# A change to a kernel

A Trainium2 kernel in Tile for eight cores. Each change is traced through the code before it is run; then its result is given, and at the end why.

## The inputs

From the reference program:

~~~python
D_MODEL = 1024
BATCH = 1
SEQ = 128
DEPTH = 1
DEC_BATCH = 1
DEC_SEQ = 128
PAST_LEN = 128
GRID_W = 64
N_HEADS = 8
HEAD_K = D_MODEL // N_HEADS
HEAD_V = D_MODEL // N_HEADS
HGRN_K = N_HEADS * HEAD_K
HGRN_V = N_HEADS * HEAD_V
CHUNK = 16
CONV_DIM = D_MODEL // 2
CONV_WIDTH = 31
N_EXPERTS = 64
N_GROUPS = 8
TOPK_GROUPS = 4
TOP_K = 8
EXPERT_FF = 256
SHARED_FF = 256
ROUTED_SCALE = 2.5
N_MOD = 6
EPS = 1e-6
IN_COLS = 3 * HGRN_K + 2 * HGRN_V + 2 * CONV_DIM + 2 * D_MODEL
kernel_name = 'hybrid_hgrn2_conformer_moe_prefix_diffusion'
_drawn_inputs = setup_float32
def setup_float32(seed: int = 0) -> dict:
    key = jax.random.key(0)
    ks = jax.random.split(key, 32)
    def nrm(k, shape, scale):
        return jax.random.normal(k, shape, jnp.float32) * scale
    d = D_MODEL
    return {
        'x_prompt': nrm(ks[0], (BATCH, SEQ, d), 1.0),
        'x_sample': nrm(ks[1], (DEC_BATCH, DEC_SEQ, d), 1.0),
        'state_hgrn': nrm(ks[2], (DEC_BATCH, DEPTH, 2, N_HEADS, HEAD_K, HEAD_V), 0.3),
        'c': nrm(ks[3], (DEC_BATCH, d), 1.0),
        'c_ctx': nrm(ks[4], (d,), 1.0),
        'w_ada': nrm(ks[5], (DEPTH, d, N_MOD * d), 0.5 * d ** -0.5),
        'b_ada': nrm(ks[6], (DEPTH, N_MOD * d), 0.02),
        'norm1_g': 1.0 + nrm(ks[7], (DEPTH, d), 0.02),
        'w_in': nrm(ks[8], (DEPTH, d, IN_COLS), d ** -0.5),
        'hgrn_lb_logits': nrm(ks[9], (DEPTH, 2, HGRN_K), 0.5),
        'hgrn_norm_g': 1.0 + nrm(ks[10], (DEPTH, HGRN_V), 0.02),
        'w_proj_hgrn': nrm(ks[11], (DEPTH, HGRN_V, d), HGRN_V ** -0.5),
        'conv_dw_w': nrm(ks[12], (DEPTH, CONV_WIDTH, CONV_DIM), CONV_WIDTH ** -0.5),
        'conv_dw_b': nrm(ks[13], (DEPTH, CONV_DIM), 0.02),
        'conv_norm_g': 1.0 + nrm(ks[14], (DEPTH, CONV_DIM), 0.02),
        'conv_norm_b': nrm(ks[15], (DEPTH, CONV_DIM), 0.02),
        'w_proj_conv': nrm(ks[16], (DEPTH, CONV_DIM, d), CONV_DIM ** -0.5),
        'w_out': nrm(ks[17], (DEPTH, d, d), d ** -0.5),
        'norm2_g': 1.0 + nrm(ks[18], (DEPTH, d), 0.02),
        'w_router': nrm(ks[19], (DEPTH, d, N_EXPERTS), d ** -0.5),
        'router_bias': nrm(ks[20], (DEPTH, N_EXPERTS), 0.01),
        'w_expert_gate_up': nrm(ks[21], (DEPTH, N_EXPERTS, d, 2 * EXPERT_FF), d ** -0.5),
        'w_expert_down': nrm(ks[22], (DEPTH, N_EXPERTS, EXPERT_FF, d), EXPERT_FF ** -0.5),
        'w_shared_gate_up': nrm(ks[23], (DEPTH, d, 2 * SHARED_FF), d ** -0.5),
        'w_shared_down': nrm(ks[24], (DEPTH, SHARED_FF, d), SHARED_FF ** -0.5),
        'final_norm_g': 1.0 + nrm(ks[25], (d,), 0.02),
    }
def setup_float32(seed=0):
    import zlib
    import numpy as np
    out = dict(_drawn_inputs(seed))
    spreads = {}
    factors = {'state_hgrn': 8.0,
     'norm1_g': 2.875,
     'hgrn_norm_g': 6.231,
     'conv_dw_b': 19.177,
     'conv_norm_g': 29.614,
     'conv_norm_b': 37.912,
     'final_norm_g': 7.965,
     'norm2_g': 4.464,
     'router_bias': 3.184}
    for name, (base, spread) in spreads.items():
        noise = np.random.default_rng([zlib.crc32(name.encode()), seed]).standard_normal(out[name].shape)
        drawn = base * np.exp(spread * noise) if base else spread * noise
        out[name] = jnp.asarray(drawn.astype(out[name].dtype))
    for name, factor in factors.items():
        out[name] = (out[name] * factor).astype(out[name].dtype)
    return out
def setup_inputs():
    return {k: jnp.asarray(v).astype(jnp.bfloat16) for k, v in setup_float32(0).items()}
~~~

## The kernel

This version passes the check below. Parts that the changes do not touch are left out, as marked.

~~~python
import numpy as np
import ml_dtypes
from concourse import mybir
import concourse.bass as bass
BF = mybir.dt.bfloat16
F32 = mybir.dt.float32
U16 = mybir.dt.uint16
AX = mybir.AxisListType
ET = mybir.EngineType
AF = mybir.ActivationFunctionType
OP = mybir.AluOpType
ALL = ("core_a", "core_b", "hbm")
GROUPS = [list(range(8))]
EPS = 1e-6
NL = 7
def input_shard_spec():
    return {
        "w_expert_gate_up": (None, ALL, None, None),
        "w_expert_down": (None, ALL, None, None),
            "state_hgrn": (None, None, None, ALL, None, None),
    }
def _decay_tables():
    j = np.arange(128)[:, None]
    t = np.arange(128)[None, :]
    masks = np.zeros((128, NL, 2, 128), np.uint16)
    for lv in range(NL):
        h = 1 << lv
        same = (j // (2 * h)) == (t // (2 * h))
        cross = ((j // h) % 2) != ((t // h) % 2)
        masks[:, lv] = ((same & cross).astype(np.uint16))[:, None, :]
    tri = np.concatenate([j <= t, j < np.arange(129)[None, :], j > t, j < t], axis=1).astype(np.float32)
    return tri, masks
def kernel(tc, ins, outs):
# ... lines 34 to 37 left out
    eye = np.eye(128, dtype=np.float32)
    cst_d = nc.inline_tensor(np.concatenate([eye, tri_np], axis=1).astype(bf), name="cst_tab")
    msk_d = nc.inline_tensor(masks_np.reshape(128, NL * 256), name="cst_msk")
    def mm(out, lhsT, rhs, start, stop):
        return nc.tensor.matmul(out, lhsT=lhsT, rhs=rhs, start=start, stop=stop)
    streams = []
    def gather(dst, src, pat, kind="repeat"):
        streams.append(0)
        stream = f"x{len(streams)}"
        with tc.collective(replica_groups=GROUPS, shared_outs=[dst], sems=1, stream=stream) as cc:
            (r,) = cc.sems
            inc = cc.remote_dma_broadcast_einops(dst, src, remote_sem=r, **{kind: pat})
            cc.wait_inc(r, inc, acquire=[dst])
    dep = mybir.DependencyInfo(mybir.DependencyClass.Sync, mybir.DependencyReason.DATA)
    V, A, P = nc.vector, nc.scalar, nc.gpsimd
    with (
        tc.sbuf_pool(name="wts", bufs=1) as wp,
        tc.sbuf_pool(name="act", bufs=1) as sp,
        tc.tile_pool(name="dr", bufs=1, space=bass.MemoryType.DRAM) as dp,
    ):
# ... lines 58 to 60 left out
        def load(out, in_, depth=4, after=None):
            d = nc.sync.dma_start(out=out, in_=in_)
            if len(sync_loads) >= depth:
                tc.add_manual_dep(d.ins, sync_loads[-depth].ins.name, dep, reason="pace")
            if after is not None:
                tc.add_manual_dep(d.ins, after.ins.name, dep, reason="gate")
            sync_loads.append(d)
            return d
        order = tc.manual_schedule(engines={ET.PE, ET.Activation, ET.DVE})
        order.__enter__()
        c2 = s1.tile([128, 2, 8], BF, name="c2")
        x = s1.tile([128, 2, 1024], BF, tag="ycT", name="x")
        cst = wp.tile([128, 641], BF, name="cst")
        prow = s1.tile([32, 128], BF, name="prow")
# ... lines 75 to 78 left out
        nc.scalar.dma_start(out=x[:, 1, :], in_=ins["x_sample"][0])
        nc.scalar.dma_start(out=cst[:, 0:128], in_=cst_d[:, 0:128])
        nc.scalar.dma_start(out=c2[:, 0, :], in_=ins["c_ctx"].rearrange("(p k) -> p k", p=128))
        prow2 = s1.tile([32, 128], BF, name="prow2")
        V.memset(prow2[:], 0.0)
        crow = s1.tile([32, 4, 64], BF, name="crow")
        crow3 = s1.tile([1, 2, 64], BF, name="crow3")
        V.memset(crow[:], 0.0)
        crow2 = s1.tile([32, 64], BF, name="crow2")
        V.memset(crow2[:], 0.0)
        wa = wp.tile([128, 8, 6, 128], BF, tag="wa", name="wa")
        wa_src = ins["w_ada"][0].rearrange("(p k) c -> p k c", p=128)
        def load_wa(m, **kw):
            load(wa[:, :, m, :], wa_src[:, :, bass.ds(pid * 128 + 1024 * m, 128)], **kw)
        wi = wp.tile([128, 8, 8, 128], BF, tag="wi", name="wi")
        wi_src = ins["w_in"][0].rearrange("(k p) c -> p k c", p=128)
        def load_wi(s, off, **kw):
            load(wi[:, :, s, :], wi_src[:, :, bass.ds(pid * 128 + off, 128)], **kw)
        load_wa(1, depth=99)
        nc.sync.dma_start(out=prow[0:6, :],
                          in_=ins["b_ada"][0].rearrange("(m c) -> m c", m=6)[:, bass.ds(pid * 128, 128)])
        nc.sync.dma_start(out=prow[6:7, :], in_=ins["norm1_g"][:, bass.ds(pid * 128, 128)])
        load_wa(0, depth=99)
        nc.gpsimd.dma_start(out=crow[1:16, 0, :], in_=ins["conv_dw_w"][0][1:30:2, bass.ds(pid * 64, 64)])
        nc.gpsimd.dma_start(out=crow[0:16, 1, :], in_=ins["conv_dw_w"][0][0:31:2, bass.ds(pid * 64, 64)])
# ... lines 104 to 112 left out
        nc.gpsimd.dma_start(out=prow2[2:10, :], in_=ins["final_norm_g"].rearrange("(k p) -> k p", k=8))
        load_wi(0, 2048, depth=3)
        load_wi(1, 3072, depth=3)
        ident = cst[:, 0:128]
        onesF = wp.tile([128, 128], F32, name="onesF")
        V.memset(onesF[:], 1.0)
        onesB = wp.tile([128, 128], BF, name="onesB")
        V.memset(onesB[:], 1.0)
        wmr = wp.tile([128, 512], BF, name="wmr")
        V.memset(wmr[:], 0.0)
        epsc = wp.tile([128, 1], F32, name="epsc")
        V.memset(epsc[:], EPS)
        upad = s1.tile([128, 2, 2, 80], BF, name="upad")
        V.memset(upad[:], 0.0)
        identF = wp.tile([128, 128], F32, name="identF")
        with tc.psum_pool(name="ps1", bufs=7) as pp:
            def bank(shape=(128, 512), dt=F32):
                return pp.tile(list(shape), dt, tag="mm", name="mm")
            def sigmoid(out, z, shape):
                zc = s1.tile(shape, F32, tag="sg_zc", name="sg_zc", bufs=2)
                V.tensor_scalar(zc[:], z, -40.0, None, op0=OP.max)
                A.activation(zc[:], zc[:], AF.Exp, scale=-1.0)
                A.activation(zc[:], zc[:], AF.Ln, bias=1.0)
                A.activation(out, zc[:], AF.Exp, scale=-1.0)
            def hilo(dst, f, eng=None):
                A.activation(dst[:, 0], f, AF.Copy)
                (eng or V).tensor_tensor(dst[:, 1], f, dst[:, 0], op=OP.subtract)
            def warm(n):
                pw = bank((128, 512))
                for i in range(n):
                    mm(pw[:], wmr[:, 0:128], wmr[:], True, True)
            def gather_parts(parts):
                streams.append(0)
                with tc.collective(replica_groups=GROUPS, shared_outs=[d for d, _ in parts], sems=len(parts),
                                   stream=f"x{len(streams)}") as cc:
                    incs = [cc.remote_dma_broadcast_einops(d, f, remote_sem=r, repeat="R p f -> S p R f")
                            for (d, f), r in zip(parts, cc.sems)]
                    for (d, _), r, inc in zip(parts, cc.sems, incs):
                        cc.wait_inc(r, inc, acquire=[d])
            def gather_hilo(snd, tag_h, tag_l, name, np_=128):
                dst = [s1.tile([np_, 8, 256], BF, tag=t, name=f"{name}{i}") for i, t in enumerate((tag_h, tag_l))]
                streams.append(0)
                with tc.collective(replica_groups=GROUPS, shared_outs=[d[:] for d in dst], sems=2,
                                   stream=f"x{len(streams)}") as cc:
                    incs = [cc.remote_dma_broadcast_einops(dst[i][:], snd[:, i], remote_sem=cc.sems[i],
                                                           repeat="R p f -> S p R f") for i in range(2)]
                    for i in range(2):
                        cc.wait_inc(cc.sems[i], incs[i], acquire=[dst[i][:]])
                return dst
            ss = s1.tile([128, 2], F32, name="ss")
            sqs = s1.tile([128, 1024], F32, tag="e0", name="sqs")
            A.activation(sqs[:], x[:, 0, :], AF.Square, accum_out=ss[:, 0:1])
            sc_e = s1.tile([128, 2, 8], F32, name="sc_e")
            scf = s1.tile([128, 2, 8], F32, name="scf")
            scb = s1.tile([128, 8, 2, 2], BF, name="scb")
            V.tensor_copy(identF[:], ident)
            V.tensor_scalar(sc_e[:], c2[:], -80.0, None, op0=OP.max)
            A.activation(sc_e[:], sc_e[:], AF.Exp, scale=-1.0)
            V.tensor_scalar(sc_e[:], sc_e[:], 1.0, None, op0=OP.add)
            V.reciprocal(sc_e[:], sc_e[:])
            V.tensor_tensor(scf[:], c2[:], sc_e[:], op=OP.mult)
            scv = scb[:].rearrange("p k h s -> p h s k")
            V.tensor_copy(scv[:, 0], scf[:])
            V.tensor_tensor(scv[:, 1], scf[:], scv[:, 0], op=OP.subtract)
            sqs2 = s1.tile([128, 1024], F32, tag="e1", name="sqs2")
            A.activation(sqs2[:], x[:, 1, :], AF.Square, accum_out=ss[:, 1:2])
            rs = s1.tile([128, 2], F32, name="rs")
            A.activation(rs[:], ss[:], AF.Ln, scale=1.0 / 1024, bias=epsc[:])
            A.activation(rs[:], rs[:], AF.Exp, scale=-0.5)
            pt = bank((128, 32), BF)
            nc.tensor.transpose(pt[:], prow[:], ident[0:32, 0:32])
            par = s1.tile([128, 8], F32, name="par")
            mods = sp.tile([128, 6, 2], F32, name="mods")
            def ada_mm(m):
                pm = bank((128, 4))
                for k in range(8):
                    mm(pm[:], wa[:, k, m, :], scb[:, k].rearrange("p h s -> p (h s)"), k == 0, k == 7)
                return pm
            pls_ = s1.tile([128, 6, 2], F32, name="pls")
            def ada(m, pm=None):
                pm = ada_mm(m) if pm is None else pm
                V.tensor_scalar(pls_[:, m, :], pm[:, 2:4], par[:, m:m + 1], None, op0=OP.add)
                V.tensor_tensor(mods[:, m, :], pm[:, 0:2], pls_[:, m, :], op=OP.add)
            pm1 = ada_mm(1)
            xs = s1.tile([128, 2, 128], F32, tag="Q", name="xs", bufs=4)
            px = [bank((128, 128)) for s in range(2)]
            for s in range(2):
                V.tensor_scalar(xs[:, s, :], x[:, s, bass.ds(pid * 128, 128)], rs[:, s:s + 1], None, op0=OP.mult)
                nc.tensor.transpose(px[s][:], xs[:, s, :], identF[:])
            V.tensor_copy(par[:, 0:7], pt[:, 0:7])
            V.tensor_scalar(par[:, 7:8], par[:, 1:2], 1.0, None, op0=OP.add)
            g1 = s1.tile([128, 2], F32, name="g1")
            V.tensor_scalar(g1[:], pm1[:, 2:4], par[:, 7:8], None, op0=OP.add)
            V.tensor_tensor(g1[:], g1[:], pm1[:, 0:2], op=OP.add)
            V.tensor_scalar(g1[:], g1[:], par[:, 6:7], None, op0=OP.mult)
            ada(0)
            warm(8)
            hs = s1.tile([128, 2, 128], F32, tag="Q", name="hs", bufs=4)
            hTs = s1.tile([128, 2, 256], BF, tag="snd", name="hTs", bufs=2)
            for s in range(2):
                A.activation(hTs[:, 0, s * 128:(s + 1) * 128], px[s][:], AF.Identity,
                             scale=g1[:, s:s + 1], bias=mods[:, 0, s:s + 1])
            for s in (1, 0):
                V.tensor_scalar(hs[:, s, :], px[s][:], g1[:, s:s + 1], mods[:, 0, s:s + 1], op0=OP.mult, op1=OP.add)
            hsf = hs[:].rearrange("p s t -> p (s t)")
            V.tensor_tensor(hTs[:, 1], hsf, hTs[:, 0], op=OP.subtract)
            hT = gather_hilo(hTs, "hTh", "hTl", "hT")
            pt2 = bank((128, 32), BF)
            nc.tensor.transpose(pt2[:], prow2[:], ident[0:32, 0:32])
            par2 = sp.tile([128, 10], F32, name="par2")
            par_cp = V.tensor_copy(par2[:], pt2[:, 0:10])
            pct = bank((128, 2, 32), BF)
            for i in range(2):
                nc.tensor.transpose(pct[:, i, :], crow[:, 2 * i:2 * i + 2, :].rearrange("p a b -> p (a b)"),
                                    ident[0:32, 0:32])
            cwT = s1.tile([128, 2, 17], BF, name="cwT")
            V.tensor_copy(cwT[:], pct[:, :, 0:17])
            pc2 = bank((64, 32), BF)
            nc.tensor.transpose(pc2[:], crow2[:], ident[0:32, 0:32])
            cpar = s1.tile([64, 3], F32, name="cpar")
            V.tensor_copy(cpar[:], pc2[:, 0:3])
            ev2 = s1.tile([128, 64], BF, name="ev2")
            V.tensor_tensor(ev2[:], ident[:, 0:64], ident[:, 64:128], op=OP.add)
            dw = wp.tile([128, 17, 2, 64], BF, name="dw")
            def taps(eng, i):
                eng.tensor_tensor(dw[:, :, i, :], ev2[:].unsqueeze(1).to_broadcast([128, 17, 64]),
                                  cwT[:, i, :].unsqueeze(2).to_broadcast([128, 17, 64]), op=OP.mult)
            taps(P, 0)
            triF = s1.tile([128, 513], F32, name="triF")
            taps(V, 1)
            def zfm(dst, s, parts=(0, 1), ks=range(8)):
                for a in parts:
                    for k in ks:
                        mm(dst, wi[:, k, s, :], hT[a][:, k, :], k == 0 and a == 0, k == 7 and a == 1)
            lfF = s1.tile([128, 2, 256], F32, tag="t2a", name="lfF")
            lk = s1.tile([128, 2, 256], F32, tag="t2b", name="lk")
            v = s1.tile([128, 2, 128], F32, name="v")
            lkp = s1.tile([128, 256], F32, name="lkp")
            pzs = [bank((128, 256)) for s in range(2)]
            for a in range(2):
                for s in range(2):
                    for k in range(8):
                        mm(pzs[s][:], hT[a][:, k, s * 128:(s + 1) * 128],
                                  wi[:, k, 0:2, :].rearrange("p a b -> p (a b)"), k == 0 and a == 0, k == 7 and a == 1)
            pxT = bank((128, 2, 128))
            xT = s1.tile([128, 2, 128], F32, name="xT")
            for s in range(2):
                xc = s1.tile([128, 128], F32, tag="K", name="xc", bufs=4)
                V.tensor_copy(xc[:], x[:, s, bass.ds(pid * 128, 128)])
                nc.tensor.transpose(pxT[:, s, :], xc[:], identF[:])
            V.tensor_copy(xT[:], pxT[:])
            load(wi[:, :, 5, 0:64], wi_src[:, :, bass.ds(pid * 64 + 5120, 64)], after=par_cp)
            load(wi[:, :, 5, 64:128], wi_src[:, :, bass.ds(pid * 64 + 5632, 64)])
            load(cst[:, 128:641], cst_d[:, 128:641])
            load_wi(2, 1024)
            load_wi(3, 0)
            msk = wp.tile([128, NL, 256], U16, name="msk")
            load(msk[:].rearrange("p a b -> p (a b)"), msk_d[:, :])
            load_wi(4, 4096)
            s0 = s1.tile([128, 2, 128], BF, name="s0")
            load(s0[:], ins["state_hgrn"][0, 0, :, 0].rearrange("d k v -> k d v"))
            load_wi(6, 6144)
            load_wi(7, 7168)
            load_wa(2)
            wpc = wp.tile([64, 8, 128], BF, name="wpc")
            load(wpc[:], ins["w_proj_conv"][0].rearrange("(k p) c -> p k c", p=64)[:, :, bass.ds(pid * 128, 128)])
            wph = wp.tile([128, 8, 128], BF, name="wph")
            load(wph[:], ins["w_proj_hgrn"][0].rearrange("(k p) c -> p k c", p=128)[:, :, bass.ds(pid * 128, 128)])
            wgu, wdn = {}, {}
            def load_expert(e, depth=4, after=None, free=0):
                tag = {4: "wa", 5: "wi", 6: "we0", 7: "we1"}.get(e, f"we{e}")
                we = wp.tile([128, 6144], BF, tag=tag, name=f"we{e}")
                g = we[:, 0:4096].rearrange("p (k f) -> p k f", k=8)
                d = we[:, 4096:6144].rearrange("p (k f) -> p k f", k=2)
                gs = ins["w_expert_gate_up"][0, e].rearrange("(k p) f -> p k f", p=128)
                for hf in range(4):
                    load(g[:, 2 * hf:2 * hf + 2, :], gs[:, 2 * hf:2 * hf + 2, :], depth=depth,
                         after=after if hf >= free else None)
                ds = ins["w_expert_down"][0, e].rearrange("(k p) f -> p k f", p=128)
                for hf in range(2):
                    load(d[:, hf:hf + 1, :], ds[:, hf:hf + 1, :], depth=depth, after=after)
                wgu[e] = g
                wdn[e] = d
            for s in range(2):
                pz = pzs[s]
                az = s1.tile([128, 256], F32, tag="Q", name="az", bufs=4)
                A.activation(az[:], pz[:], AF.Abs)
                A.activation(az[:], az[:], AF.Exp, scale=-1.0)
                A.activation(az[:], az[:], AF.Ln, bias=1.0)
                V.scalar_tensor_tensor(lfF[:, s], pz[:], 0.0, az[:], op0=OP.min, op1=OP.subtract)
                V.tensor_tensor(lk[:, s], lfF[:, s], pz[:], op=OP.subtract)
            V.tensor_copy(triF[:], cst[:, 128:641])
            pu = bank((128, 256))
            zfm(pu[:], 5)
            pv = [bank((128, 128)) for s in range(2)]
            for s in range(2):
                for a in range(2):
                    for k in range(8):
                        mm(pv[s][:], hT[a][:, k, s * 128:(s + 1) * 128], wi[:, k, 2, :],
                           k == 0 and a == 0, k == 7 and a == 1)
            su = s1.tile([128, 256], F32, tag="K", name="su", bufs=4)
            sv = s1.tile([64, 256], F32, tag="K", name="sv", bufs=4)
            V.tensor_scalar(su[64:128, :], pu[64:128, :], -40.0, None, op0=OP.max)
            A.activation(su[64:128, :], su[64:128, :], AF.Exp, scale=-1.0)
            A.activation(su[64:128, :], su[64:128, :], AF.Ln, bias=1.0)
            A.activation(sv[:], su[64:128, :], AF.Exp, scale=-1.0)
            uf = s1.tile([64, 256], F32, tag="Q", name="uf", bufs=4)
            V.tensor_tensor(uf[:], pu[0:64, :], sv[:], op=OP.mult)
            ufv = uf[:].rearrange("p (s t) -> p s t", s=2)
            uhl = s1.tile([64, 2, 2, 128], BF, name="uhl")
            V.tensor_copy(uhl[:, 0], ufv)
            V.tensor_tensor(uhl[:, 1], ufv, uhl[:, 0], op=OP.subtract)
            A.activation(upad[0:64, :, :, 8:72], uhl[:, :, :, 0:128:2], AF.Copy)
            V.tensor_copy(upad[64:128, :, :, 8:72], uhl[:, :, :, 1:128:2])
            lfp = s1.tile([128, 256], F32, name="lfp")
            P.tensor_copy(lfp[:], lfF[:, 0])
            P.tensor_copy(lkp[:], lk[:, 0])
            pb = [bank((128, 2, 128 + d)) for d in range(2)]
            for d in range(2):
                for s in range(2):
                    mm(pb[d][:, s, :], lfF[:, s, d * 128:(d + 1) * 128], triF[:, 128 * d:128 * d + 128 + d], True, True)
            plk = bank((128, 2, 2, 128))
            for d in range(2):
                for s in range(2):
                    nc.tensor.transpose(plk[:, d, s, :], lk[:, s, d * 128:(d + 1) * 128], identF[:])
            bF = s1.tile([128, 2, 128], F32, name="bF")
            bB = s1.tile([128, 2, 129], F32, name="bB")
            A.activation(bF[:], pb[0][:], AF.Copy)
            A.activation(bB[:], pb[1][:], AF.Copy)
            kk = s1.tile([128, 2, 256], F32, tag="t2c", name="kk")
            A.activation(kk[:], plk[:].rearrange("p d s t -> p d (s t)"), AF.Exp)
            for s in range(2):
                V.tensor_copy(v[:, s, :], pv[s][:])
            bkF = s1.tile([128, 2, 128], F32, tag="K", name="bkF", bufs=4)
            bkB = s1.tile([128, 2, 128], F32, tag="K", name="bkB", bufs=4)
            V.tensor_tensor(bkF[:], plk[:, 0], bF[:], op=OP.subtract)
            V.tensor_tensor(bkB[:], plk[:, 1], bB[:, :, 0:128], op=OP.add)
            pcv = bank((128, 2, 64))
            for jj in range(17):
                for a in range(2):
                    mm(pcv[:], dw[:, jj].rearrange("p a b -> p (a b)"), upad[:, a, :, jj:jj + 64],
                       jj == 0 and a == 0, False)
            mm(pcv[:], crow3[:].rearrange("p a b -> p (a b)"), onesB[0:1, :].rearrange("p (a b) -> p a b", a=2), False, True)
            pq = bank((128, 256))
            zfm(pq[:], 3)
            DK = s1.tile([128, NL, 2, 128], F32, tag="e0", name="DK")
            DQ = s1.tile([128, NL, 2, 128], F32, tag="e1", name="DQ")
            bB0 = bB[:, :, 0:128]
            def level_exponents(lv):
                h = 1 << lv
                nb = 64 // h
                def half(ap, i):
                    return ap.rearrange("p s (n two h) -> p s n two h", two=2, h=h)[:, :, :, i, :]
                def anchor(ap, i):
                    a = ap.rearrange("p s (n w) -> p s n w", w=2 * h)[:, :, :, i:i + 1]
                    return a.to_broadcast([128, 2, nb, h])
                V.tensor_tensor(half(DK[:, lv], 0), half(bkF[:], 0), anchor(bF[:], h - 1), op=OP.add)
                V.tensor_tensor(half(DK[:, lv], 1), half(bkB[:], 1), anchor(bB0, h), op=OP.subtract)
                P = nc.gpsimd if lv < 6 else V
                P.tensor_tensor(half(DQ[:, lv], 1), half(bF[:], 1), anchor(bF[:], h - 1), op=OP.subtract)
                P.tensor_tensor(half(DQ[:, lv], 0), anchor(bB0, h), half(bB0, 0), op=OP.subtract)
            uc = s1.tile([64, 512], F32, tag="t2a", name="uc")
            ucv = uc[:, 0:256].rearrange("p (s t two) -> p s t two", s=2, two=2)
            for i in range(2):
                A.activation(ucv[:, :, :, i], pcv[64 * i:64 * i + 64], AF.Copy)
            A.activation(uc[:, 256:512], uc[:, 0:256], AF.Square)
            pst = bank((1, 512))
            mm(pst[:], onesF[0:64, 0:1], uc[:], True, True)
            qT = s1.tile([128, 256], F32, name="qT")
            for g0, g1_ in ((0, 3), (3, NL)):
# ... lines 383 to 390 left out
            e0 = s1.tile([128, 2, 128], F32, name="e0x")
# ... lines 392 to 394 left out
            ks = s1.tile([128, 256], F32, tag="w1", name="ks", bufs=8)
            V.tensor_tensor(ks[:], kk[:, 0, :], kk[:, 1, :], op=OP.add)
            cst1 = s1.tile([1, 512], F32, tag="t2b", name="cst1")
            cst_op = A.activation(cst1[:], pst[:], AF.Copy)
            load_wa(3, depth=3, after=cst_op)
            load_wa(4, depth=3)
            load_wa(5, depth=3)
            wo = wp.tile([128, 8, 128], BF, name="wo")
            load(wo[:], ins["w_out"][0].rearrange("(k p) c -> p k c", p=128)[:, :, bass.ds(pid * 128, 128)], depth=3)
            wr = wp.tile([128, 8, 64], BF, name="wr")
            load(wr[:], ins["w_router"][0].rearrange("(k p) c -> p k c", p=128), depth=7)
            wro = wp.tile([128, 64], BF, name="wro")
            load(wro[:], ins["w_router"][0][bass.ds(pid * 128, 128), :], depth=7)
            rb = sp.tile([128, 64], BF, name="rb")
            load(rb[:], ins["router_bias"][0].partition_broadcast(128), depth=7)
            cst8 = s1.tile([8, 512], F32, name="cst8")
            gather(cst8[:], cst1[:], "R p f -> S (R p) f")
            c8 = s1.tile([8, 2, 512], BF, name="c8")
            P.tensor_copy(c8[:, 0], cst8[:])
            P.tensor_tensor(c8[:, 1], cst8[:], c8[:, 0], op=OP.subtract)
            def scale_q(g0, g1_):
                dq = DQ[:, g0:g1_].rearrange("p l s t -> p l (s t)")
                V.tensor_tensor(dq, dq, qT[:].unsqueeze(1).to_broadcast([128, g1_ - g0, 256]), op=OP.mult)
            S = s1.tile([128, 2, 128], F32, name="S")
            pls = {}
            def level_mm(lv):
                pls[lv] = bank((128, 2, 128))
                for s in range(2):
                    mm(pls[lv][:, s, :], DK[:, lv, s, :], DQ[:, lv, s, :], True, True)
            def level_pred(lv):
                V.copy_predicated(S[:].rearrange("p a b -> p (a b)"), msk[:, lv, :],
                                  pls[lv][:].rearrange("p a b -> p (a b)"))
# ... lines 427 to 431 left out
            pg = pp.tile([128, 256], F32, tag="pg", name="pg", bufs=1)
# ... lines 433 to 436 left out
            for lv in range(3, NL):
                level_mm(lv)
            for lv in range(3):
                level_pred(lv)
            q0 = s1.tile([128, 2, 128], F32, name="q0")
            V.tensor_tensor(q0[:], e0[:], qT[:, 128:256].unsqueeze(1).to_broadcast([128, 2, 128]), op=OP.mult)
            for lv in range(3, NL):
                level_pred(lv)
            pcs = bank((64, 512))
            for a in range(2):
                mm(pcs[:], onesB[0:8, 0:64], c8[:, a], a == 0, a == 1)
            zfm(pg[:], 4, (1,))
            s0f = s1.tile([128, 2, 128], F32, name="s0f")
            P.tensor_copy(s0f[:], s0[:])
            cm = s1.tile([64, 256], F32, tag="w1", name="cm", bufs=8)
            cm2 = s1.tile([64, 256], F32, tag="w1", name="cm2", bufs=8)
            csg = s1.tile([64, 256], F32, tag="w1", name="csg", bufs=8)
            ycf = s1.tile([64, 256], F32, tag="w1", name="ycf", bufs=8)
            yc = s1.tile([64, 2, 256], BF, tag="snd", name="yc", bufs=2)
            zc = s1.tile([64, 256], F32, tag="sg_zc", name="zc", bufs=2)
            og = s1.tile([128, 256], F32, tag="w1", name="og", bufs=8)
            sgz = s1.tile([128, 256], F32, tag="sg_zc", name="sgz", bufs=2)
            pgs = s1.tile([128, 256], F32, tag="Q", name="pgs", bufs=4)
            A.activation(cm2[:], pcs[:, 0:256], AF.Square, scale=1.0 / 512)
            V.scalar_tensor_tensor(cm[:], pcs[:, 0:256], -1.0 / 512, uc[:, 0:256], op0=OP.mult, op1=OP.add)
            V.scalar_tensor_tensor(cm2[:], pcs[:, 256:512], 1.0 / 512, cm2[:], op0=OP.mult, op1=OP.subtract)
            V.tensor_scalar(sgz[:], pg[:], -40.0, None, op0=OP.max)
            A.activation(sgz[:], sgz[:], AF.Exp, scale=-1.0)
            A.activation(sgz[:], sgz[:], AF.Ln, bias=1.0)
            V.tensor_scalar(cm2[:], cm2[:], 0.0, None, op0=OP.max)
            V.tensor_scalar(pgs[:], pg[:], par2[:, 1:2], None, op0=OP.mult)
            po = bank((128, 2, 128))
            mm(po[:, 1, :], s0f[:, 0, :], q0[:, 0, :], True, False)
            mm(po[:, 1, :], s0f[:, 1, :], q0[:, 1, :], False, False)
            mm(po[:, 1, :], v[:, 1, :], S[:, 1, :], False, True)
            mm(po[:, 0, :], v[:, 0, :], S[:, 0, :], True, True)
            osq = s1.tile([128, 256], F32, tag="w1", name="osq", bufs=8)
            ogo = s1.tile([128, 256], F32, tag="w1", name="ogo", bufs=8)
            orr = s1.tile([128, 256], F32, tag="w1", name="orr", bufs=8)
            oT = s1.tile([128, 2, 256], BF, tag="snd", name="oT", bufs=2)
            pof = po[:].rearrange("p a b -> p (a b)")
            pga = bank((128, 2, 256))
            pms = bank((128, 256))
            pke = bank((128, 2, 128))
            A.activation(osq[:], pof, AF.Square)
            A.activation(sgz[:], sgz[:], AF.Exp, scale=-1.0)
            A.activation(cm2[:], cm2[:], AF.Ln, bias=epsc[0:64, :])
            A.activation(cm2[:], cm2[:], AF.Exp, scale=-0.5)
            for d in range(2):
                mm(pke[:, d, :], triF[:, 257 + 128 * d:385 + 128 * d], lfp[:, d * 128:(d + 1) * 128], True, True)
            zfm(pga[:, 0, :], 6, (0,), range(0, 3))
            mm(pms[:], onesF[:], osq[:], True, True)
            zfm(pga[:, 0, :], 6, (0,), range(3, 8))
            zfm(pga[:, 0, :], 6, (1,))
            zfm(pga[:, 1, :], 7)
            V.tensor_tensor(og[:], pgs[:], sgz[:], op=OP.mult)
            V.tensor_tensor(ogo[:], pof, og[:], op=OP.mult)
            V.tensor_tensor(cm[:], cm[:], cm2[:], op=OP.mult)
            A.activation(orr[:], pms[:], AF.Ln, scale=1.0 / 128, bias=epsc[:])
            A.activation(orr[:], orr[:], AF.Exp, scale=-0.5)
            V.tensor_tensor(oT[:, 0], ogo[:], orr[:], op=OP.mult)
            V.tensor_scalar(cm[:], cm[:], cpar[:, 1:2], cpar[:, 2:3], op0=OP.mult, op1=OP.add)
            V.tensor_scalar(zc[:], cm[:], -40.0, None, op0=OP.max)
            A.activation(zc[:], zc[:], AF.Exp, scale=-1.0)
            A.activation(zc[:], zc[:], AF.Ln, bias=1.0)
            A.activation(csg[:], zc[:], AF.Exp, scale=-1.0)
            V.tensor_tensor(ogo[:], ogo[:], orr[:], op=OP.mult)
            V.tensor_tensor(oT[:, 1], ogo[:], oT[:, 0], op=OP.subtract)
            V.tensor_tensor(yc[:, 0], cm[:], csg[:], op=OP.mult)
            V.tensor_tensor(ycf[:], cm[:], csg[:], op=OP.mult)
            V.tensor_tensor(yc[:, 1], ycf[:], yc[:, 0], op=OP.subtract)
            oTa = gather_hilo(oT, "e1", "ol", "oTa")
            ycT = gather_hilo(yc, "ycT", "yl", "ycT", 64)
            gab = s1.tile([128, 2, 256], F32, tag="t2c", name="gab")
            sigmoid(gab[:], pga[:], [128, 2, 256])
            ke = s1.tile([128, 256], F32, tag="w1", name="ke", bufs=8)
            ke_op = V.tensor_tensor(ke[:], pke[:].rearrange("p a b -> p (a b)"), lkp[:], op=OP.add)
            A.activation(ke[:], ke[:], AF.Exp)
            load_expert(0, depth=4, after=ke_op, free=2)
            def proj(dst, w, act, parts=(0, 1)):
                for a in parts:
                    for k in range(8):
                        mm(dst, w[:, k, :], act[a][:, k, :], k == 0 and a == 0, k == 7 and a == 1)
            pyb = bank((128, 256))
            pya = bank((128, 256))
            for a in range(2):
                proj(pya[:], wph, oTa, (a,))
            for a in range(2):
                proj(pyb[:], wpc, ycT, (a,))
            yb = s1.tile([128, 256], F32, tag="w1", name="yb", bufs=8)
            ya = s1.tile([128, 256], F32, tag="w1", name="ya", bufs=8)
            V.tensor_tensor(ya[:], pya[:], gab[:, 0, :], op=OP.mult)
            V.tensor_tensor(yb[:], pyb[:], gab[:, 1, :], op=OP.mult)
            mT = s1.tile([128, 2, 256], BF, tag="snd", name="mT", bufs=2)
            V.tensor_tensor(mT[:, 0], ya[:], yb[:], op=OP.add)
            V.tensor_tensor(ya[:], ya[:], yb[:], op=OP.add)
            V.tensor_tensor(mT[:, 1], ya[:], mT[:, 0], op=OP.subtract)
            mTh = s1.tile([128, 8, 256], BF, tag="hTh", name="mTh")
            mTl = [s1.tile([128, 8, 128], BF, tag=("hTl", "ycT")[s], name=f"mTl{s}") for s in range(2)]
            gather_parts([(mTh[:], mT[:, 0])] + [(mTl[s][:], mT[:, 1, s * 128:(s + 1) * 128]) for s in range(2)])
            psf = bank((128, 2, 128))
            for d in range(2):
                mm(psf[:, d, :], ke[:, d * 128:(d + 1) * 128], v[:, 0, :], True, True)
            st = sp.tile([128, 2, 128], BF, name="st")
            V.tensor_copy(st[:], psf[:])
            for m in (3, 5, 2, 4):
                ada(m)
            md = s1.tile([128, 4], F32, name="md")
            V.tensor_copy(md[:, 0:2], mods[:, 3, :])
            V.tensor_copy(md[:, 2:4], mods[:, 5, :])
            mda = sp.tile([128, 8, 4], F32, name="mda")
            gather(mda[:], md[:], "R p f -> S p R f")
            G2 = s1.tile([128, 2], F32, name="G2")
            V.tensor_scalar(G2[:], mods[:, 4, :], 1.0, par2[:, 0:1], op0=OP.add, op1=OP.mult)
            warm(6)
            gG = s1.tile([128, 2], F32, name="gG")
            V.tensor_tensor(gG[:], G2[:], mods[:, 2, :], op=OP.mult)
            xG = s1.tile([128, 2, 128], F32, tag="w1", name="xG", bufs=8)
            for s in range(2):
                V.tensor_scalar(xG[:, s], xT[:, s], G2[:, s:s + 1], None, op0=OP.mult)
            wroF = s1.tile([128, 64], F32, name="wroF")
            V.tensor_copy(wroF[:], wro[:])
            pmx = bank((128, 2, 128))
            for k in range(8):
                mm(pmx[:].rearrange("p a b -> p (a b)"), wo[:, k, :], mTh[:, k, :], k == 0, False)
            for s in range(2):
                for k in range(8):
                    mm(pmx[:, s, :], wo[:, k, :], mTl[s][:, k, :], False, k == 7 and s == 1)
            xf = s1.tile([128, 2, 128], F32, tag="w1", name="xf", bufs=8)
            af = s1.tile([128, 2, 128], F32, tag="w1", name="af", bufs=8)
            xsq = s1.tile([128, 2, 128], BF, name="xsq")
            for s in range(2):
                V.scalar_tensor_tensor(xf[:, s], pmx[:, s, :], mods[:, 2, s:s + 1], xT[:, s, :],
                                       op0=OP.mult, op1=OP.add)
                A.activation(xsq[:, s], xf[:, s], AF.Square)
            for s in range(2):
                V.scalar_tensor_tensor(af[:, s], pmx[:, s, :], gG[:, s:s + 1], xG[:, s], op0=OP.mult, op1=OP.add)
            warm(5)
            psr = bank((1, 256))
            mm(psr[:], onesB[:, 0:1], xsq[:].rearrange("p s t -> p (s t)"), True, True)
            ssr = s1.tile([1, 256], F32, name="ssr")
            A.activation(ssr[:], psr[:], AF.Copy)
            ssa = s1.tile([8, 256], F32, name="ssa")
            gather(ssa[:], ssr[:], "R p f -> S (R p) f")
            plp = bank((128, 2, 64))
            for s in range(2):
                mm(plp[:, s, :], af[:, s, :], wroF[:], True, True)
            lgp = s1.tile([128, 2, 64], F32, name="lgp")
            V.tensor_copy(lgp[:], plp[:])
            lga = sp.tile([128, 8, 128], F32, name="lga")
            gather(lga[:], lgp[:].rearrange("p s f -> p (s f)"), "R p f -> S p R f")
            warm(3)
            pr2 = bank((128, 256))
            mm(pr2[:], onesF[0:8, :], ssa[:], True, True)
            pr3 = bank((128, 2))
            for s in range(2):
                mm(pr3[:, s:s + 1], ssa[:, s * 128:(s + 1) * 128], onesF[0:8, 0:1], True, True)
            rsf = s1.tile([128, 2, 128], F32, name="rsf")
            A.activation(rsf[:], pr2[:].rearrange("p (s t) -> p s t", s=2), AF.Ln, scale=1.0 / 1024, bias=epsc[:])
            A.activation(rsf[:], rsf[:], AF.Exp, scale=-0.5)
            r2 = sp.tile([128, 2], F32, name="r2")
            A.activation(r2[:], pr3[:], AF.Ln, scale=1.0 / 1024, bias=epsc[:])
            A.activation(r2[:], r2[:], AF.Exp, scale=-0.5)
            s2hl = sp.tile([128, 2, 8, 2], BF, name="s2hl")
            V.tensor_copy(s2hl[:, 0], mda[:, :, 0:2])
            V.tensor_tensor(s2hl[:, 1], mda[:, :, 0:2], s2hl[:, 0], op=OP.subtract)
            pbs = bank((128, 2, 64))
            for s in range(2):
                for k in range(8):
                    for a in range(2):
                        mm(pbs[:, s, :], s2hl[:, a, k, s:s + 1].to_broadcast([128, 128]), wr[:, k, :],
                           k == 0 and a == 0, k == 7 and a == 1)
            bs = sp.tile([128, 2, 64], F32, name="bs")
            warm(4)
            h2f = s1.tile([128, 2, 128], F32, tag="w1", name="h2f", bufs=8)
            h2s = s1.tile([128, 2, 128], BF, name="h2s")
            V.tensor_tensor(h2f[:], af[:], rsf[:], op=OP.mult)
            A.activation(h2s[:, 1], h2f[:, 1], AF.Identity, bias=mods[:, 3, 1:2])
            h2i = V.tensor_scalar(h2s[:, 0], h2f[:, 0], mods[:, 3, 0:1], None, op0=OP.add)
            h2x = sp.tile([128, 8, 2, 128], BF, name="h2x")
            gather_parts([(h2x[:, :, s, :], h2s[:, s]) for s in range(2)])
            lg4 = s1.tile([128, 4, 128], F32, name="lg4")
            V.tensor_tensor(lg4[:], lga[:, 0:4], lga[:, 4:8], op=OP.add)
            V.tensor_tensor(lg4[:, 0:2], lg4[:, 0:2], lg4[:, 2:4], op=OP.add)
            lgs = sp.tile([128, 2, 64], F32, name="lgs")
            V.tensor_tensor(lgs[:].rearrange("p s f -> p (s f)"), lg4[:, 0], lg4[:, 1], op=OP.add)
            V.tensor_copy(bs[:], pbs[:])
            xfb = s1.tile([128, 8, 2, 16], BF, name="xfb")
            A.activation(xfb[:].rearrange("p r s a -> p s r a"), xf[:].rearrange("p s (r a) -> p s r a", r=8), AF.Copy)
            xm = sp.tile([128, 8, 32], BF, name="xm")
            gather(xm[:], xfb[:].rearrange("p r s a -> p r (s a)"), "R p S f -> S p R f", kind="rearrange")
            sd = dp.tile([2, 8, 128, 128], BF, name="sd")
            gather(sd[:], st[:], "R p d f -> S d R p f")
        order.__exit__(None, None, None)
        s1_cm.__exit__(None, None, None)
        s2_cm = tc.sbuf_pool(name="moe", bufs=1, reuse_waits="tile")
        sp2 = s2_cm.__enter__()
        with (
            tc.psum_pool(name="ps2", bufs=1, reuse_waits="tile") as pp,
            tc.manual_schedule(engines={ET.PE, ET.Activation, ET.DVE}),
        ):
            def gub(shape=(128, 2, 256), dt=F32):
                return pp.tile(list(shape), dt, tag="gu", name="gu", bufs=4)
            for e in range(1, 4):
                load_expert(e, depth=4, after=h2i if e == 1 else None)
            wsg = sp2.tile([128, 8, 512], BF, name="wsg")
            wsg_src = ins["w_shared_gate_up"][0].rearrange("(k p) c -> p k c", p=128)
            for i in range(4):
                load(wsg[:, 2 * i:2 * i + 2, :], wsg_src[:, 2 * i:2 * i + 2, :], depth=4)
            wsd = sp2.tile([128, 2, 1024], BF, name="wsd")
            wsd_src = ins["w_shared_down"][0].rearrange("(f p) c -> p f c", p=128)
            for i in range(2):
                load(wsd[:, i, :], wsd_src[:, i, :], depth=4)
            for e in (4, 5):
                load_expert(e, depth=4)
            hown = sp2.tile([128, 8, 2, 16], BF, name="hown")
            P.tensor_copy(hown[:], h2x[:, :, :, bass.ds(pid * 16, 16)])
            sce = sp2.tile([128, 2, 64], F32, name="sce")
# ... lines 655 to 660 left out
            ya_ps = [pp.tile([128, 2, 256], F32, name=f"yac{i}") for i in range(4)]
# ... lines 662 to 676 left out
            def act_tile(e):
                if e not in ats:
                    ats[e] = sp2.tile([128, 2, 256], BF, tag="at", name="at", bufs=4)
                return ats[e]
            def glu(e, f, pgu):
                at = act_tile(e)
                sg = sp2.tile([128, 256], BF, tag="sg", name="sg", bufs=3)
                A.activation(sg[:], pgu[:, 0, :], AF.Silu)
                V.tensor_tensor(at[:, f, :], pgu[:, 1, :], sg[:], op=OP.mult)
            at8 = sp2.tile([128, 2, 32], BF, name="at8")
            sg8 = sp2.tile([128, 2, 32], BF, name="sg8")
            def shared_up():
                pg8 = gub((128, 4, 32))
                for c in range(4):
                    for k in range(8):
                        mm(pg8[:, c, :], wsg[:, k, c * 128:(c + 1) * 128], hown[:, k].rearrange("p s a -> p (s a)"),
                           k == 0, k == 7)
                A.activation(sg8[:], pg8[:, 0:2, :], AF.Silu)
                V.tensor_tensor(at8[:], pg8[:, 2:4, :], sg8[:], op=OP.mult)
            def weigh(e):
                V.tensor_tensor(ats[e][:], ats[e][:], cmb[:, e, :].unsqueeze(1).to_broadcast([128, 2, 256]), op=OP.mult)
            def down(e):
                for c in range(8):
                    for f in range(2):
                        mm(ya_ps[c // 2][:, c % 2, :], wdn[e][:, f, c * 128:(c + 1) * 128], ats[e][:, f, :],
                           e == 0 and f == 0 and c % 2 == 0, e == 7 and f == 1 and c % 2 == 1)
            scr = sp2.tile([128, 2, 64], F32, name="scr")
# ... lines 704 to 707 left out
            sel = sp2.tile([128, 2, 8, 8], F32, name="sel")
            V.tensor_tensor(sel[:].rearrange("p s a b -> p s (a b)"), scr[:],
                            rb[:].unsqueeze(1).to_broadcast([128, 2, 64]), op=OP.add)
            t8 = sp2.tile([128, 2, 8, 8], F32, name="t8")
# ... lines 712 to 714 left out
            grp = sp2.tile([128, 2, 8], F32, name="grp")
            V.tensor_tensor(grp[:], t8[:, :, :, 0], t8[:, :, :, 1], op=OP.add)
            g8 = sp2.tile([128, 2, 8], F32, name="g8")
            gm = sp2.tile([128, 2, 8], F32, name="gm")
# ... lines 719 to 723 left out
            e8 = sp2.tile([128, 2, 8], F32, name="e8")
            cwt = sp2.tile([128, 2, 64], F32, name="cwt")
            sm = sp2.tile([128, 2], F32, name="sm")
# ... lines 727 to 733 left out
            cw8 = sp2.tile([128, 2, 8], BF, name="cw8")
# ... lines 735 to 737 left out
            cmb = sp2.tile([128, 8, 256], BF, name="cmb")
            def combine(e2):
                pcb = gub((128, 2, 2, 128))
                for ei in range(2):
                    for s in range(2):
                        mm(pcb[:, ei, s, :], cw8[:, s, 2 * e2 + ei:2 * e2 + ei + 1].to_broadcast([128, 128]),
                           ident, True, True)
                A.activation(cmb[:, 2 * e2:2 * e2 + 2, :].rearrange("p a b -> p (a b)"),
                             pcb[:].rearrange("p a b c -> p (a b c)"), AF.Copy)
# ... lines 747 to 753 left out
            for e in range(2, 9):
# ... lines 755 to 773 left out
                if e in (2, 3):
                    load_expert(4 + e, depth=4)
            st_out = nc.sync.dma_start(out=outs[2][0, 0].rearrange("d r k v -> (d r k) v"),
                                       in_=sd[:].rearrange("d r k v -> (d r k) v"))
            tc.add_manual_dep(st_out.ins, sync_loads[-1].ins.name, dep, reason="after the weights")
            A.preload_act_table_set("natural_log_exp_and_others")
            ysb = [sp2.tile([128, 8, 4, 32], BF, name=f"ysb{i}") for i in range(2)]
            yrx = [sp2.tile([128, 8, 128], BF, name=f"yrx{i}") for i in range(2)]
# ... lines 782 to 805 left out
            xo = sp2.tile([128, 8, 2, 16], F32, name="xo")
            xq = sp2.tile([128, 8, 32], BF, name="xq")
            xn = sp2.tile([128, 8, 32], BF, name="xn")
# ... lines 809 to 826 left out
            rf = sp2.tile([32, 1], F32, name="rf")
            A.activation(rf[:], pfs[:], AF.Ln, scale=1.0 / 1024, bias=epsc[0:32, :])
            A.activation(rf[:], rf[:], AF.Exp, scale=-0.5)
            ot = sp2.tile([32, 8, 128], BF, name="ot")
            V.tensor_scalar(ot[:, 0:4], ptr[0][:], rf[:], None, op0=OP.mult)
            A.activation(ot[:, 4:8], ptr[1][:], AF.Copy, scale=rf[:])
            yall = [sp2.tile([128, 1024], BF, name=f"yall{s}") for s in range(2)]
# ... lines 834 to 846 left out
~~~

## The check

Each version is built for the chip and then run in the instruction-level simulator with its race detector on. The run must end, and the outputs must be finite and agree with the reference within bounds. A version can fail by a data race, a semaphore race, a deadlock, NaN or inf, wrong values, a read of memory that it has not written, or a refusal by the build. The simulator fills memory that was never written with NaN and refuses most reads of bytes that still belong to an earlier tile. Tile gives a tile its slot at its first write; tiles of one tag take their slots in the order in which the code first writes them, while other ready work may be reordered; a deadlock over slots is found when the kernel is built.

## Change 1, to the kernel above

~~~diff
--- before.py
+++ after.py
@@ -240,6 +240,7 @@
             taps(P, 0)
             triF = s1.tile([128, 513], F32, name="triF")
             taps(V, 1)
+            V.tensor_copy(triF[:], cst[:, 128:641])
             def zfm(dst, s, parts=(0, 1), ks=range(8)):
                 for a in parts:
                     for k in ks:
@@ -301,7 +302,6 @@
                 A.activation(az[:], az[:], AF.Ln, bias=1.0)
                 V.scalar_tensor_tensor(lfF[:, s], pz[:], 0.0, az[:], op0=OP.min, op1=OP.subtract)
                 V.tensor_tensor(lk[:, s], lfF[:, s], pz[:], op=OP.subtract)
-            V.tensor_copy(triF[:], cst[:, 128:641])
             pu = bank((128, 256))
             zfm(pu[:], 5)
             pv = [bank((128, 128)) for s in range(2)]
@@ -512,7 +512,7 @@
             ke = s1.tile([128, 256], F32, tag="w1", name="ke", bufs=8)
             ke_op = V.tensor_tensor(ke[:], pke[:].rearrange("p a b -> p (a b)"), lkp[:], op=OP.add)
             A.activation(ke[:], ke[:], AF.Exp)
-            load_expert(0, depth=4, after=ke_op, free=2)
+            load_expert(0, depth=7, after=ke_op, free=4)
             def proj(dst, w, act, parts=(0, 1)):
                 for a in parts:
                     for k in range(8):
@@ -571,7 +571,7 @@
                 A.activation(xsq[:, s], xf[:, s], AF.Square)
             for s in range(2):
                 V.scalar_tensor_tensor(af[:, s], pmx[:, s, :], gG[:, s:s + 1], xG[:, s], op0=OP.mult, op1=OP.add)
-            warm(5)
+            warm(4)
             psr = bank((1, 256))
             mm(psr[:], onesB[:, 0:1], xsq[:].rearrange("p s t -> p (s t)"), True, True)
             ssr = s1.tile([1, 256], F32, name="ssr")
~~~

### Trace

1. Hunk by hunk.
 - Hunk 1 adds `V.tensor_copy(triF[:], cst[:, 128:641])` directly after `taps(V, 1)`. It reads `cst` columns 128..640 (bf16, 513 columns) and writes `triF` [128, 513] F32.
 - Hunk 2 removes the same copy from after the `az` loop, before `pu = bank((128, 256))`.
 - Hunk 3 changes `load_expert(0, ...)` from `depth=4, free=2` to `depth=7, free=4`. It touches tag `we0` in `wp` and the manual edges of six sync-queue loads.
 - Hunk 4 changes `warm(5)` to `warm(4)` before `psr`. It touches one bank of tag `mm`, and `wmr`.

2. Hunk 4. `warm(n)` takes `pw = bank((128, 512))` and issues n matmuls `mm(pw[:], wmr[:, 0:128], wmr[:], True, True)`. With n = 4 the bank is still taken and first written once, so the order in which tiles take the 7 `mm` slots is the same. Each matmul has start and stop set, and nothing reads `pw`. `wmr` comes from `V.memset(wmr[:], 0.0)`. No value changes.

3. Hunk 3, gates. The question is whether a looser gate lets a load overwrite live data or wait in a circle. In `load_expert`, the gate of the gate_up pieces is `after if hf >= free else None`. Before, hf = 2 and 3 waited on `ke_op`; with free = 4, none of hf = 0..3 does. The two down pieces keep `after=after`. The tag is `we0`; its only other printed user is expert 6, through `load_expert(4 + e, depth=4)` at e = 2, much later. Expert 0 is therefore the first holder and there is no earlier tile to overwrite.

4. Hunk 3, pacing. The loads ahead of it in code are, from the last backwards: `rb`, `wro`, `wr`, `wo`, `wa` 5, `wa` 4, `wa` 3. With depth 7, hf = 0 waits on `sync_loads[-7]`, which is `wa` 3. Then hf = 1 waits on `wa` 4, hf = 2 on `wa` 5, hf = 3 on `wo`, the first down piece on `wr` and the last on `wro`. Every edge points backwards. `ke_op` reads `pke` and `lkp`; `pke` comes from `triF` and `lfp`, so it needs none of the expert loads. No cycle closes.

5. Hunks 1 and 2. The question is who writes `cst[:, 128:641]` before the new place of the copy. The tile is `cst = wp.tile([128, 641], BF, name="cst")`. The early load is `nc.scalar.dma_start(out=cst[:, 0:128], in_=cst_d[:, 0:128])`, which covers columns 0..127 (the identity) only. The other printed write is `load(cst[:, 128:641], cst_d[:, 128:641])`.

6. Position of that load. After the new copy the code runs: `def zfm`, the `pzs` matmuls, the `xc` transposes, `V.tensor_copy(xT[:], pxT[:])`, the two `wi` slot-5 loads, and then `load(cst[:, 128:641], ...)`. The old copy stood after this load; the new one stands before it.

7. What the dependency tracker makes of it. Tile derives dependencies from the order in which instructions are traced. At the new place the copy has no earlier writer for columns 128..640, so it gets no wait for that data. The later load sees a reader in front of it, so the edge becomes a write-after-read: the DMA waits for the copy. Could the DMA still land first by luck? That edge forbids it, and DVE is under `manual_schedule`, so the copy keeps its place among the vector instructions. Nor is this a data race: the two accesses are ordered, in the wrong direction.

8. Could a left-out line fill these columns? Lines 75-78 and 104-112 are not printed. The printed full-range load of exactly these 513 columns is the one that serves the table, and the verdict rests on it.

9. Consequence. `cst` has its slot since the identity load, but bytes 256..1281 of each partition are unwritten when the copy reads them. All 513 columns of `triF` would take the NaN fill. The first user is `mm(pb[d][:, s, :], lfF[...], triF[:, 128 * d:...], True, True)`, then `bF` and `bB`, the decay exponents, and `pke`. The read by the copy precedes all of these. The copy itself is legal: an SBUF to SBUF bf16 to fp32 cast on the vector engine, within both shapes.

10. Weighing. Hunks 3 and 4 close. The moved copy is certain on every schedule, because the only printed fill of the range is ordered after it. Any NaN in `pb` would be a follow-on of that read. The forecast is a read of memory that was never written, at the `triF` copy.

Verdict before the run: it reads memory that it has not written, or goes out of bounds (chance of passing: 4 in 100).

### Result

The version read memory that it had not written, or went out of bounds.

~~~text
concourse.bass_interp.WorkerFailure: Worker process crashed during simulation: 1 (exit code 1), 2 (exit code 1), 3 (exit code 1), 4 (exit code 1), 5 (exit code 1), 6 (exit code 1), 7 (exit code 1), 8 (exit code 1)
Worker 1 raised RuntimeError: Attempt to read data for sbuf tensor cst_116 (id: 8) accessed memory that's uninitialized
(The other workers' errors are in this exception's `raised`, and on stderr.)
~~~

## Trying a fix

Steps 5 to 7 found it. The message's `cst_116` is tile `cst`, whose columns 128 to 640 the moved copy reads before they are filled. The repair must trace `load(cst[:, 128:641], ...)` ahead of the early copy, which then stays where the change put it.

~~~diff
--- before.py
+++ after.py
@@ -240,4 +240,5 @@
             taps(P, 0)
             triF = s1.tile([128, 513], F32, name="triF")
+            load(cst[:, 128:641], cst_d[:, 128:641], after=par_cp)
             taps(V, 1)
             V.tensor_copy(triF[:], cst[:, 128:641])
@@ -265,5 +266,4 @@
             load(wi[:, :, 5, 0:64], wi_src[:, :, bass.ds(pid * 64 + 5120, 64)], after=par_cp)
             load(wi[:, :, 5, 64:128], wi_src[:, :, bass.ds(pid * 64 + 5632, 64)])
-            load(cst[:, 128:641], cst_d[:, 128:641])
             load_wi(2, 1024)
             load_wi(3, 0)
~~~

The copy now has an earlier writer for all 513 columns and waits for it. The load's gate, `par_cp`, precedes `taps(V, 1)` on the vector engine, and its pacing edge points to an earlier load, so no circle forms although the vector engine waits there. The two slot 5 loads move one place later in the pacing list, with edges still backwards. No tile or slot is added. The loosened expert edges from the change remain the small risk. Chance of passing: 93 in 100.

The patched version passed the check.

The run confirms that the load traced before the copy, with the later load gone, passes the check; the patched version was not run on a chip. It cures the fault and keeps the early copy. Given up is the place of the slot 5 loads, now behind the table load, and the vector engine waits at the copy, ahead of the `xc` copies. `after=par_cp`, not needed for the cure, was not tested alone.

## Why change 1 failed

The rule comes from the order in which the code issues accesses: Tile makes a read of an SBUF tile wait for the writers of its bytes traced before it, not by itself for one traced after it, and a write of those bytes traced after it waits for the read. In the passing kernel the copy stood after the `az` loop, behind the load of the same columns, and so waited for it.

By the code a chip would be harmed too: `triF`, which feeds `pb` and `pke`, would be built from whatever SBUF held. That is not run.

The trace in hindsight. The forecast was right, and steps 5 to 7 decided it. The count holds: 641 - 128 = 513 columns, bytes 256 to 1281 of each partition. The pacing targets in step 4, from `wa` 3 to `wro`, also recount correctly.

Step 8 rested on left-out lines 75-78 and 104-112. The message settles that nothing there filled the whole range in time, since the other printed reads of `cst` before the copy, through `ident`, stay within the loaded columns 0 to 127. Step 9's "would take the NaN fill" was not reached, since the read was refused first. The patched version leaves the `load_expert(0, depth=7, ...)` and `warm(4)` lines alone and passed, in keeping with steps 2 to 4.

To carry over. When a read moves earlier in traced code, find the writes that together cover the columns it reads and check that they still precede the read; an earlier load into other columns of the same tile, here `cst[:, 0:128]`, does not cover it.
